# A change to a kernel

A Trainium2 kernel in raw Bass. Each change is traced through the code before it is run; then its result is given, and at the end why.

## The inputs

From the reference program:

~~~python
D_MODEL = 2048
BATCH = 1
SEQ = 256
DEPTH = 2
HEAD_DIM = 128
SB_HEADS = 6
RET_HEADS = 4
DSA_HEADS = 6
D_SB = SB_HEADS * HEAD_DIM
D_RET = RET_HEADS * HEAD_DIM
D_DSA = DSA_HEADS * HEAD_DIM
D_MIX = D_SB + D_RET + D_DSA
KV_RANK = 256
IDX_HEADS = 8
IDX_DIM = 64
IDX_SCALE = IDX_DIM ** -0.5 * IDX_HEADS ** -0.5
TOPK_MAX = 256
Q_BLOCK = 128
RET_CHUNK = 128
N_EXPERTS = 16
N_GROUPS = 4
EXPERTS_PER_GROUP = N_EXPERTS // N_GROUPS
TOP_K_EXPERTS = 2
D_FF_EXPERT = 512
LN_EPS = 1e-5
RMS_EPS = 1e-6
GN_EPS = 1e-6
DEEPNORM_ALPHA = (2 * DEPTH) ** 0.25
DEEPNORM_BETA = (8 * DEPTH) ** -0.25
SPLITS = (D_SB, D_SB, D_SB,
          D_RET, D_RET, D_RET, D_RET,
          D_DSA, KV_RANK, IDX_HEADS * IDX_DIM, IDX_DIM, IDX_HEADS)
D_IN = sum(SPLITS)
kernel_name = 'hybrid_sb_ret_dsa_grouped_moe_deepnorm'
_drawn_inputs = setup_inputs
def setup_inputs(seed: int = 0) -> dict:
    key = jax.random.key(seed)
    ks = jax.random.split(key, 16)
    f32 = jnp.float32
    nrm = lambda k, shp, sc: jax.random.normal(k, shp, f32) * sc
    return {
        'x': nrm(ks[0], (BATCH, SEQ, D_MODEL), 1.0),
        'w_in': nrm(ks[1], (DEPTH, D_MODEL, D_IN), D_MODEL ** -0.5),
        'w_kv_up': nrm(ks[2], (DEPTH, KV_RANK, DSA_HEADS * 2 * HEAD_DIM), KV_RANK ** -0.5),
        'kv_norm_g': 1.0 + nrm(ks[3], (DEPTH, KV_RANK), 0.02),
        'ret_gn_g': 1.0 + nrm(ks[4], (DEPTH, D_RET), 0.02),
        'w_o': nrm(ks[5], (DEPTH, D_MIX, D_MODEL), D_MIX ** -0.5 * DEEPNORM_BETA),
        'ln1_g': 1.0 + nrm(ks[6], (DEPTH, D_MODEL), 0.02),
        'ln1_b': nrm(ks[7], (DEPTH, D_MODEL), 0.02),
        'w_router': nrm(ks[8], (D_MODEL, N_EXPERTS), D_MODEL ** -0.5),
        'w_gate': nrm(ks[9], (DEPTH, N_EXPERTS, D_MODEL, D_FF_EXPERT), D_MODEL ** -0.5),
        'w_up': nrm(ks[10], (DEPTH, N_EXPERTS, D_MODEL, D_FF_EXPERT), D_MODEL ** -0.5),
        'w_down': nrm(ks[11], (DEPTH, N_EXPERTS, D_FF_EXPERT, D_MODEL), D_FF_EXPERT ** -0.5 * DEEPNORM_BETA),
        'ln2_g': 1.0 + nrm(ks[12], (DEPTH, D_MODEL), 0.02),
        'ln2_b': nrm(ks[13], (DEPTH, D_MODEL), 0.02),
    }
def setup_inputs(seed=0):
    import zlib
    import numpy as np
    out = dict(_drawn_inputs(seed))
    spreads = {}
    factors = {'kv_norm_g': 3.618}
    for name, (base, spread) in spreads.items():
        noise = np.random.default_rng([zlib.crc32(name.encode()), seed]).standard_normal(out[name].shape)
        drawn = base * np.exp(spread * noise) if base else spread * noise
        out[name] = __import__('jax').numpy.asarray(drawn.astype(out[name].dtype))
    for name, factor in factors.items():
        out[name] = (out[name] * factor).astype(out[name].dtype)
    return out
~~~

## The kernel

This version passes the check below. Parts that the changes do not touch are left out, as marked.

~~~python
from contextlib import ExitStack
import concourse.bass as bass
from concourse import mybir
F32 = mybir.dt.float32
I32 = mybir.dt.int32
U32 = mybir.dt.uint32
ALU = mybir.AluOpType
ACT = mybir.ActivationFunctionType
AX_X = mybir.AxisListType.X
P = 128
D_MODEL, SEQ, DEPTH = 2048, 256, 2
TILES = SEQ // P
HEAD_DIM = 128
SB_HEADS, RET_HEADS, DSA_HEADS = 6, 4, 6
KV_RANK, IDX_HEADS, IDX_DIM = 256, 8, 64
TOPK = min(256, SEQ // 4)
N_EXPERTS, N_GROUPS, D_FF = 16, 4, 512
PER_GROUP = N_EXPERTS // N_GROUPS
LN_EPS, RMS_EPS, GN_EPS = 1e-5, 1e-6, 1e-6
ALPHA = (2 * DEPTH) ** 0.25
SCALE = HEAD_DIM ** -0.5
IDX_SCALE = IDX_DIM ** -0.5 * IDX_HEADS ** -0.5
NEG = -1.0e30
TAKEN = -3.0e38
C_SBQ = 0
C_SBK = C_SBQ + SB_HEADS * HEAD_DIM
C_SBV = C_SBK + SB_HEADS * HEAD_DIM
C_RQ = C_SBV + SB_HEADS * HEAD_DIM
C_RK = C_RQ + RET_HEADS * HEAD_DIM
C_RV = C_RK + RET_HEADS * HEAD_DIM
C_RG = C_RV + RET_HEADS * HEAD_DIM
C_DQ = C_RG + RET_HEADS * HEAD_DIM
C_CKV = C_DQ + DSA_HEADS * HEAD_DIM
C_QI = C_CKV + KV_RANK
C_KI = C_QI + IDX_HEADS * IDX_DIM
C_W = C_KI + IDX_DIM
D_IN = C_W + IDX_HEADS
KT = D_MODEL // P
NW = 512
KU = 4
CHUNK_UNITS = KT // KU
RING = 8
CHUNKS = [10, 11, 9, 8, 0, 1, 2, 5, 6, 4, 7, 3]
WO_CHUNKS = D_MODEL // NW
IN_UNITS = len(CHUNKS) * CHUNK_UNITS
WO_UNITS = WO_CHUNKS * CHUNK_UNITS
EXPERT_UNITS = 3 * CHUNK_UNITS
MOE = IN_UNITS + WO_UNITS
SLOTS = P
ROWS = 2 * SEQ
COUNTS = 4 * N_EXPERTS + 2
OVER_W, OVER_X, OVER_PE, OVER_ACT, OVER_DVE, OVER_LINK = 16 * EXPERT_UNITS, 32, 10, 6, 5, 3
RT_END = 5 * D_MODEL + 8 * TILES * N_EXPERTS
PAIRS = N_EXPERTS // 2 - 1
PAIR_UNITS = 2 * EXPERT_UNITS
LAYER_UNITS = IN_UNITS + WO_UNITS + N_EXPERTS * EXPERT_UNITS
LAYER_TURNS = LAYER_UNITS // RING
FRONT_0 = MOE
FRONT_ODD = FRONT_0 + 2 * CHUNK_UNITS
BACK_EVEN = FRONT_ODD + 2 * CHUNK_UNITS
FRONT_EVEN = BACK_EVEN + CHUNK_UNITS
BACK_ODD = FRONT_EVEN + 2 * CHUNK_UNITS
LAST = PAIRS * PAIR_UNITS
BACK_LAST = BACK_EVEN + LAST + CHUNK_UNITS
TRI = 3 * P
MOST_OVERS = DEPTH * (ROWS // (SLOTS + 1))
T_ID = 0
T_SUM = T_ID + P
T_NONE = T_SUM + P
T_STRICT = T_NONE + P
T_NSTRICT = T_STRICT + P
T_CAUSAL = T_NSTRICT + P
T_DECAY = T_CAUSAL + P
T_COS = T_DECAY + RET_HEADS * TRI
T_SIN = T_COS + TILES * HEAD_DIM
T_RANK = T_SIN + TILES * HEAD_DIM
T_COLS = T_RANK + N_EXPERTS
T_SLOT = T_COLS
T_ALL = T_SLOT + SLOTS
WO_ORDER = [(n, q) for n in (0, 1) for q in (0, 3)] + [(n, q) for n in (0, 1) for q in (1, 2)]
WO_ORDER += [(n, q) for n in range(2, WO_CHUNKS) for q in (0, 3, 1, 2)]
def width(n):
    return min(NW, D_IN - n * NW)
# ... lines 84 to 134 left out
STEPS = plan()
DRAIN = {"qiT": "act", "ckvT": "dve", "kiT": "act", "idx": "act", "kv": "act", "dqT": "dve", "log": "dve",
         "pT": "act", "out": "dve", "sbT": "act", "z": "dve", "arg": "act", "sbo": "act", "rT": "dve",
         "rs": "dve", "ro": "dve", "ryT": "dve"}
FILLS = [s for s in STEPS if s[0] in DRAIN]
FILL_AT = {s: n for n, s in enumerate(FILLS)}
BANKS = 4
def reads(kind, h):
    return {"idx": [("qiT", h // 4), ("kiT", 0)], "kv": [("ckvT", 0)], "log": [("kv", h), ("dqT", h)],
            "out": [("pT", h)], "z": [("sbT", h)], "arg": [("sbT", h)], "rs": [("rT", h)],
            "sbo": [("arg", h)], "ro": [("rs", h)]}.get(kind, [])
DRAINS = {e: sum(DRAIN[s[0]] == e for s in FILLS) for e in ("act", "dve")}
DRAIN_AT = {s: sum(DRAIN[r[0]] == DRAIN[s[0]] for r in FILLS[:n + 1]) for n, s in enumerate(FILLS)}
ACT_LINKS = 16
DVE_LINKS = 164
POOL_LINKS = 7
XT_FILLS = TILES * KT // 4
NORMS = 4
(N_CKV, N_RET, N_LN1, N_LN2) = range(NORMS)
def trunk(nc, x, w_in, w_kv_up, kv_norm_g, ret_gn_g, w_o, ln1_g, ln1_b, w_router,
          w_gate, w_up, w_down, in_g, in_b, ln_cols, tables, out):
    with ExitStack() as ctx:
        def sb(name, *shape):
            return ctx.enter_context(nc.sbuf_tensor(name, [P, *shape], F32))
        def sem(name):
            return ctx.enter_context(nc.semaphore(name))
        ring = sb("ring", RING, KU, NW)
        xs = sb("xs", TILES, D_MODEL)
        xT = sb("xT", KT, SEQ)
# ... lines 164 to 167 left out
        wr = sb("wr", KT, N_EXPERTS)
# ... lines 169 to 176 left out
        st = sb("st", TILES, 4, 6)
        mv = sb("mv", TILES * RET_HEADS, 2)
        var = sb("var", TILES * RET_HEADS)
        rstd = sb("rstd", TILES * RET_HEADS)
        nt = sb("nt", TILES * RET_HEADS)
# ... lines 182 to 184 left out
        wts = sb("wts", 2, TILES)
        place = ctx.enter_context(nc.sbuf_tensor("place", [P, 2 * TILES], U32))
        overs = sb("overs", 1)
        counts = ctx.enter_context(nc.sbuf_tensor("counts", [P, COUNTS], I32))
# ... lines 189 to 196 left out
        xg = [proj[:, (2 + i) * D_MODEL:(3 + i) * D_MODEL] for i in range(2)]
# ... lines 198 to 204 left out
        yb = [yT[:, i * KT // 2:(i + 1) * KT // 2, :].rearrange("p k s -> p (k s)") for i in range(2)]
        pp = [ctx.enter_context(nc.psum_tensor(f"pp{i}", [P, NW], F32)) for i in range(4)]
        pb = [ctx.enter_context(nc.psum_tensor(f"pb{i}", [P, NW], F32)) for i in range(BANKS)]
# ... lines 208 to 216 left out
        xt_act = sem("xt_act")
        xt_dve = sem("xt_dve")
# ... lines 219 to 233 left out
        var_ready = sem("var_ready")
        root_ready = sem("root_ready")
        mix_added = sem("mix_added")
        normed = sem("normed")
# ... lines 238 to 256 left out
        back_in = [sem(f"back_in{i}") for i in range(2 * TILES)]
# ... lines 258 to 270 left out
        def freed(l, unit):
            return l * LAYER_UNITS + (RING + unit + 1)
        def wait_drained(eng, l, *steps):
            for which, semaphore in (("act", act_drained), ("dve", dve_drained)):
                at = [DRAIN_AT[s] for s in steps if DRAIN[s[0]] == which]
                if at:
                    eng.wait_ge(semaphore, l * DRAINS[which] + max(at))
        def wait_filled(eng, l, step):
            eng.wait_ge(filled, l * len(FILLS) + FILL_AT[step] + 1)
        def bank(step):
            return pb[FILL_AT[step] % BANKS]
        def wait_apart(eng, semaphore, value):
            eng.wait_ge(semaphore, value)
            eng.sem_inc(waited, 1)
        def col(c, t, n=P):
            return pr[:, t, c:c + n]
        def kvn(r):
            return cols(C_CKV + r * P)
        def cols(c):
            return pr[:, :, c:c + P]
        def xT_parts(i, f):
            t, k = f // (KT // 4), f % (KT // 4) * 4
            return [(xT[:, k + j, t * P:(t + 1) * P], pb[f % BANKS][:, j * P:(j + 1) * P],
                     ln_col[:, 2 * i, k + j:k + j + 1], ln_col[:, 2 * i + 1, k + j:k + j + 1]) for j in range(4)]
        x_sorted = nc.dram_tensor("x_sorted", (ROWS + SLOTS, D_MODEL), F32, kind="Internal").ap()
        y_sorted = nc.dram_tensor("y_sorted", (ROWS + SLOTS, D_MODEL), F32, kind="Internal").ap()
        def window(eng, e, table):
            return eng.value_load(counts[0:1, bass.ds(e + table * N_EXPERTS, 1)], min_val=0, max_val=ROWS)
        def tokens(eng, e):
            return eng.value_load(counts[0:1, bass.ds(e + N_EXPERTS, 1)], min_val=0, max_val=SEQ)
        def overs_before(eng, e):
            return eng.value_load(counts[0:1, bass.ds(e + 3 * N_EXPERTS, 1)], min_val=0, max_val=MOST_OVERS)
        def most_tokens(eng):
            return eng.value_load(counts[0:1, COUNTS - 2:COUNTS - 1], min_val=0, max_val=SEQ)
        block = ctx.enter_context(nc.Block())
        @block.sync
        def _(sp):
            for t in range(TILES):
                sp.dma_start(xs[:, t, :], x[0, t * P:(t + 1) * P, :]).then_inc(x_in[t], 16)
            sp.sem_inc(over_x, 16)
            with sp.Fori(0, DEPTH) as l:
                g = 0
                def unit(src, dst, base, g):
                    if g % RING == 0:
                        wait_apart(sp, slots_free, base + g + 1)
                    else:
                        sp.wait_ge(slots_free, base + g + 1)
                    sp.dma_start(dst, src).then_inc(unit_in[g % RING], 16)
# ... lines 319 to 329 left out
                def front(e, u, pair):
                    for i, w in enumerate((w_gate, w_up)):
                        for q in range(CHUNK_UNITS):
                            src = w[bass.ds(l * N_EXPERTS + e, 1), q * KU * P:(q + 1) * KU * P, :]
                            unit(src.rearrange("a (k p) n -> p (a k) n", p=P), ring[:, u % RING, :, :],
                                 l * LAYER_UNITS + pair * PAIR_UNITS, u)
                            u += 1
                def back(e, u, pair):
                    for c in range(WO_CHUNKS):
                        src = w_down[bass.ds(l * N_EXPERTS + e, 1), :, c * NW:(c + 1) * NW]
                        unit(src.rearrange("a (k p) n -> p (a k) n", p=P), ring[:, u % RING, :, :],
                             l * LAYER_UNITS + pair * PAIR_UNITS, u)
                        u += 1
# ... lines 343 to 353 left out
                with sp.If(most > SLOTS):
                    wait_apart(sp, slots_free, (l + 1) * LAYER_UNITS + RING)
                    wait_apart(sp, y_out, (l + 1) * (16 * N_EXPERTS) + 32)
                    with sp.Fori(0, N_EXPERTS) as e:
                        n = tokens(sp, e)
                        with sp.If(n > SLOTS):
                            m = overs_before(sp, e)
                            first = window(sp, e, 2)
                            sp.dma_start(xg[0], x_sorted[bass.ds(first, SLOTS), :]).then_inc(over_x, 16)
                            for i, w in enumerate((w_gate, w_up)):
                                for q in range(CHUNK_UNITS):
# ... lines 365 to 372 left out
                            wait_apart(sp, over_dve, (m + 1) * OVER_DVE)
                            sp.dma_start(y_sorted[bass.ds(first, SLOTS), :], yb[0]).then_inc(over_x, 16)
                            wait_apart(sp, over_w, (m + 1) * OVER_W)
                            wait_apart(sp, over_x, (m + 1) * OVER_X + 16)
            for t in range(TILES):
                sp.wait_ge(scaled, DEPTH * 2 * TILES + t + 1)
                sp.dma_start(out[0, t * P:(t + 1) * P, :], xs[:, t, :]).then_inc(out_done, 16)
            sp.wait_ge(out_done, 16 * TILES)
            sp.wait_ge(cols_in, 16 * (DEPTH + 1))
        @block.gpsimd
        def _(pool):
# ... lines 384 to 388 left out
            with pool.Fori(0, DEPTH) as l:
                def link(ins):
                    links[0] += 1
                    ins.then_inc(pool_link, 1)
                    pool.wait_ge(pool_link, l * POOL_LINKS + links[0])
                pool.wait_ge(chunk_out, l * len(CHUNKS) + 10)
                n = 0
                for c in (C_RQ, C_RK):
                    for t in range(TILES):
# ... lines 398 to 400 left out
                        half = HEAD_DIM // 2
                        def table(first, n):
                            return tab[:, first:first + n].unsqueeze(1).broadcast_to([P, RET_HEADS, n])
                        pool.tensor_tensor(a, v, table(T_COS + t * P, P), ALU.mult)
# ... lines 405 to 414 left out
                for t in range(TILES):
                    for c in range(2):
                        pool.indirect_dma_start(
                            x_sorted, bass.IndirectOffsetOnAxis(ap=place[:, c * TILES + t:c * TILES + t + 1], axis=0),
                            xs[:, t, :], None).then_inc(sorted_out, 16)
                wait_apart(pool, sorted_out, (l + 1) * 64)
                def load(e, par):
                    first = window(pool, e, 0)
                    wait_apart(pool, xw_filled, (l * N_EXPERTS + e) * 4)
                    pool.dma_start(xg[par], x_sorted[bass.ds(first, SLOTS), :]).then_inc(xg_in[par], 16)
                def store(e, par):
                    first = window(pool, e, 0)
                    n = l * N_EXPERTS + e
                    wait_apart(pool, y_copied, n * 4 + 6)
                    wait_apart(pool, y_out, n * 16 + 32)
                    pool.dma_start(y_sorted[bass.ds(first, SLOTS), :], yb[par]).then_inc(y_out, 16)
                for e in (1, 2):
                    load(e, e % 2)
# ... lines 433 to 451 left out
        def _(act):
            act.dma_start(ln_col[:, :, :], ln_cols[0]).then_inc(cols_in, 16)
            act.dma_start(ident, tables[:, T_ID:T_ID + P]).then_inc(ident_in, 16)
            act.dma_start(tab[:, P:T_COLS], tables[:, P:T_COLS]).then_inc(consts_in, 16)
            act.dma_start(wr[:, :, :], w_router.rearrange("(k p) e -> p k e", p=P)).then_inc(consts_in, 16)
            act.dma_start(ln_g, in_g[0:1].broadcast_to([P, D_MODEL])).then_inc(lnp_in, 16)
            act.dma_start(ln_b, in_b[0:1].broadcast_to([P, D_MODEL])).then_inc(lnp_in, 16)
            act.sem_inc(hT_ready, 1)
            act.sem_inc(xw_copied, 1)
            links = [0]
            with act.Fori(0, DEPTH) as l:
                def link(ins):
                    links[0] += 1
                    ins.then_inc(act_link, 1)
                    act.wait_ge(act_link, l * ACT_LINKS + links[0])
                def root(which, n):
                    act.wait_ge(var_ready, l * NORMS + which + 1)
                    link(act.activation(rstd[:, 0:n], var[:, 0:n], ACT.Ln))
                    act.activation(rstd[:, 0:n], rstd[:, 0:n], ACT.Exp, scale=-0.5).then_inc(root_ready, 1)
                def copy_xT(i):
                    act.wait_ge(cols_in, l * 16 + 16)
                    for f in range(0, XT_FILLS, 2):
                        act.wait_ge(xt_filled, l * (2 * XT_FILLS) + (i * XT_FILLS + f + 1))
                        for to, out_of, gain, bias in xT_parts(i, f):
                            last = act.activation(to, out_of, ACT.Identity, scale=gain, bias=bias)
                        last.then_inc(xt_act, 1)
                act.wait_ge(xt_filled, l * (2 * XT_FILLS) + 1)
                act.dma_start(kvup[:, :, :],
                              w_kv_up[bass.ds(l, 1)].rearrange("a (r p) n -> p (a r) n", p=P)).then_inc(layer_in, 16)
# ... lines 481 to 485 left out
                for kind, h in STEPS:
# ... lines 487 to 528 left out
                    elif kind == "z":
                        wait_filled(act, l, step)
                        link(act.activation(sba[:, h, :], bank(step)[:, 0:TRI], ACT.Abs))
                        link(act.activation(sba[:, h, :], sba[:, h, :], ACT.Exp, scale=-1.0))
                        act.activation(sba[:, h, :], sba[:, h, :], ACT.Ln, bias=1.0).then_inc(ln_ready, 1)
                    elif kind == "arg":
                        wait_filled(act, l, step)
                        act.activation(sba[:, h, :], bank(step)[:, 0:TRI], ACT.Exp).then_inc(act_drained, 1)
                    elif kind == "sbo":
                        wait_filled(act, l, step)
                        act.activation(yT[:, h, :], bank(step)[:, 0:SEQ], ACT.Copy).then_inc(act_drained, 1)
                    elif kind == "gn":
                        act.wait_ge(chunk_out, l * len(CHUNKS) + 11)
                        act.wait_ge(rot_ready, l + 1)
                        act.activation(sig_g, pr[:, :, C_RG:C_RG + RET_HEADS * P], ACT.Exp,
                                       scale=-1.0).then_inc(gexp_ready, 1)
                        root(N_RET, TILES * RET_HEADS)
                act.wait_ge(dve_drained, (l + 1) * DRAINS["dve"])
# ... lines 547 to 549 left out
                act.dma_start(slot, tables[:, T_SLOT:T_SLOT + SLOTS]).then_inc(slot_in, 16)
                root(N_LN1, TILES)
                copy_xT(1)
                act.wait_ge(scaled, l * (2 * TILES) + 2 * TILES)
                act.dma_start(ln_g, in_g[bass.ds(l + 1, 1)].broadcast_to([P, D_MODEL])).then_inc(lnp_in, 16)
                act.dma_start(ln_b, in_b[bass.ds(l + 1, 1)].broadcast_to([P, D_MODEL])).then_inc(lnp_in, 16)
                act.wait_ge(xt_act, (l + 1) * XT_FILLS)
                act.wait_ge(xt_dve, (l + 1) * XT_FILLS)
                act.dma_start(ln_col[:, :, :], ln_cols[bass.ds(l + 1, 1)].rearrange("a p i k -> p (a i) k")).then_inc(
                    cols_in, 16)
                act.wait_ge(rmax_ready, l + 1)
                act.activation(rt[:, 1], rt[:, 0], ACT.Exp).then_inc(rexp_ready, 1)
                def copy_window(e, par):
                    for f in range(4):
                        act.wait_ge(xw_filled, (l * N_EXPERTS + e) * 4 + (f + 5))
                        act.activation(xT[:, 4 * f:4 * f + 4, par * P:(par + 1) * P],
                                       pb[3][:, :].rearrange("p (k s) -> p k s", k=4), ACT.Copy).then_inc(xw_copied, 1)
                def front(e, par, u, pair, more=True):
                    if more:
                        copy_window(e + 1, 1 - par)
                    n = l * N_EXPERTS + e
                    act.wait_ge(slots_free, l * LAYER_UNITS + pair * PAIR_UNITS + (RING + u + CHUNK_UNITS))
                    act.wait_ge(hT_filled, n + 1)
                    act.activation(sg[par], pp[2 * par][:, :], ACT.Exp, scale=-1.0).then_inc(gate_exp, 1)
                def back(e, par):
                    act.wait_ge(hT_filled, l * N_EXPERTS + e + 3)
                    act.activation(hT[par], pb[0][:, :], ACT.Copy).then_inc(hT_ready, 1)
                copy_window(0, 0)
                front(0, 0, FRONT_0, 0, more=False)
# ... lines 579 to 589 left out
                with act.If(most > SLOTS):
                    with act.Fori(0, N_EXPERTS) as e:
                        n = tokens(act, e)
                        with act.If(n > SLOTS):
                            m = overs_before(act, e)
                            for f in range(4):
                                act.wait_ge(over_pe, m * OVER_PE + (f + 1))
                                act.activation(xT[:, 4 * f:4 * f + 4, 0:P],
                                               pb[3][:, :].rearrange("p (k s) -> p k s", k=4),
                                               ACT.Copy).then_inc(over_act, 1)
                            act.wait_ge(over_pe, m * OVER_PE + 5)
                            act.activation(sg[0], pp[0][:, :], ACT.Exp, scale=-1.0).then_inc(over_act, 1)
                            act.wait_ge(over_pe, m * OVER_PE + 6)
                            act.activation(hT[0], pb[0][:, :], ACT.Copy).then_inc(over_act, 1)
                root(N_LN2, TILES)
            assert links[0] == ACT_LINKS, links
        @block.tensor
        def _(pe):
            pe.sem_inc(slots_free, RING)
            pe.sem_inc(hT_filled, 2)
            pe.sem_inc(xw_filled, 4)
            pe.wait_ge(ident_in, 16)
            mm = pe.matmul
            with pe.Fori(0, DEPTH) as l:
                def transpose_x(i):
                    for f in range(XT_FILLS):
                        t, k = f // (KT // 4), f % (KT // 4) * 4
                        if k == 0:
                            pe.wait_ge(normed, l * (2 * TILES) + (i * TILES + t + 1))
                            if i == 0:
                                pe.wait_ge(x_in[t], 16)
                        if f >= BANKS:
                            pe.wait_ge((xt_act, xt_dve)[f % 2], l * XT_FILLS + ((i * XT_FILLS + f - BANKS) // 2 + 1))
                        for j in range(4):
                            last = pe.transpose(pb[f % BANKS][:, j * P:(j + 1) * P],
                                                xs[:, t, (k + j) * P:(k + j + 1) * P], ident)
                        last.then_inc(xt_filled, 1)
                def project_out(u):
                    n, q = WO_ORDER[u]
                    if n >= 2 and q == 0:
                        pe.wait_ge(mix_added, l * WO_CHUNKS + n - 1)
                    i = (IN_UNITS + u) % RING
                    pe.wait_ge(unit_in[i], l * (16 * LAYER_TURNS) + 16 * ((IN_UNITS + u) // RING + 1))
                    for t in range(TILES):
                        for kk in range(KU):
                            last = mm(pp[2 * (n % 2) + t][:, :], yT[:, q * KU + kk, t * P:(t + 1) * P],
                                      ring[:, i, kk, :], start=(q == 0 and kk == 0), stop=(q == 2 and kk == KU - 1))
                    last.then_inc(slots_free, 1)
                transpose_x(0)
                pe.wait_ge(xt_act, l * XT_FILLS + XT_FILLS // 2)
                pe.wait_ge(xt_dve, l * XT_FILLS + XT_FILLS // 2)
                for kind, h in STEPS:
                    step = (kind, h)
                    if kind in DRAIN:
                        f = FILL_AT[step]
                        wait_drained(pe, l, *FILLS[max(f - BANKS, 0):max(f - BANKS + 1, 0)], *reads(kind, h))
                        b = bank(step)
                    if kind == "proj":
                        c, q = h // CHUNK_UNITS, h % CHUNK_UNITS
                        w = width(CHUNKS[c])
                        if q == 0 and c >= 2:
                            pe.wait_ge(chunk_out, l * len(CHUNKS) + c - 1)
                        slot = h % RING
                        pe.wait_ge(unit_in[slot], l * (16 * LAYER_TURNS) + 16 * (h // RING + 1))
                        for t in range(TILES):
                            for kk in range(KU):
                                k = q * KU + kk
                                last = mm(pp[2 * (c % 2) + t][:, 0:w], xT[:, k, t * P:(t + 1) * P],
                                          ring[:, slot, kk, 0:w], start=(k == 0), stop=(k == KT - 1))
                        last.then_inc(slots_free, 1)
                    elif kind == "wo":
                        if h == 0:
# ... lines 662 to 680 left out
                    elif kind == "idx":
                        r = slice(IDX_DIM * (h % 2), IDX_DIM * (h % 2) + IDX_DIM)
                        c = C_QI + (h // 2) * P
                        mm(b[:, 0:P], pr[r, 0, c:c + P], dkv[r, 1, 0:P], start=True, stop=True)
                        mm(b[:, P:TRI], pr[r, 1, c:c + P], dkv[r, 1, 0:SEQ], start=True, stop=True).then_inc(filled, 1)
                    elif kind == "kv":
                        pe.wait_ge(layer_in, l * 48 + 48)
# ... lines 688 to 700 left out
                    elif kind == "log":
                        q = cols(C_DQ + h * P)
                        mm(b[:, 0:P], q[:, 0, :], dkv[:, h % 2, 0:P], start=True, stop=True)
                        mm(b[:, P:TRI], q[:, 1, :], dkv[:, h % 2, 0:SEQ], start=True, stop=True).then_inc(filled, 1)
                    elif kind == "pT":
                        pe.wait_ge(p_ready, l * DSA_HEADS + h + 1)
# ... lines 707 to 709 left out
                    elif kind == "out":
                        mm(b[:, 0:P], dkv[:, h % 2, 2 * P:3 * P], dp[:, h % 2, 0:P], start=True, stop=True)
                        mm(b[:, P:SEQ], dkv[:, h % 2, 2 * P:3 * P], dp[:, h % 2, P:SEQ], start=True, stop=False)
                        mm(b[:, P:SEQ], dkv[:, h % 2, 3 * P:4 * P], dp[:, h % 2, SEQ:TRI],
                           start=False, stop=True).then_inc(filled, 1)
                    elif kind in ("sbT", "rT"):
                        if kind == "sbT":
# ... lines 717 to 739 left out
                    elif kind == "sbo":
# ... lines 741 to 743 left out
                        mm(b[:, P:SEQ], col(C_SBV + h * P, 1), sba[:, h, SEQ:TRI], start=False,
                           stop=True).then_inc(filled, 1)
                    elif kind == "ro":
                        pe.wait_ge(chunk_out, l * len(CHUNKS) + 11)
# ... lines 748 to 750 left out
                        mm(b[:, P:SEQ], a[:, SEQ:TRI], col(C_RV + h * P, 1), start=False,
                           stop=True).then_inc(filled, 1)
                    elif kind == "ryT":
                        pe.wait_ge(gn_ready, l + 1)
                        for j in range(4):
                            last = pe.transpose(b[:, j * P:(j + 1) * P],
                                                ro[:, j % 2, (2 * h + j // 2) * P:(2 * h + j // 2 + 1) * P], ident)
                        last.then_inc(filled, 1)
                transpose_x(1)
                pe.wait_ge(xt_act, (l + 1) * XT_FILLS)
                pe.wait_ge(xt_dve, (l + 1) * XT_FILLS)
                for t in range(TILES):
                    for k in range(KT):
                        last = mm(pb[1][:, t * N_EXPERTS:(t + 1) * N_EXPERTS], xT[:, k, t * P:(t + 1) * P], wr[:, k, :],
                                  start=(k == 0), stop=(k == KT - 1))
                last.then_inc(route_filled, 1)
                pe.wait_ge(chosen, l + 1)
                b = pb[2]
                mm(b[:, 0:N_EXPERTS], tab[:, T_STRICT:T_STRICT + P], rt[:, 2, 0, :], start=True, stop=True)
                mm(b[:, N_EXPERTS:2 * N_EXPERTS], tab[:, T_STRICT:T_STRICT + P], rt[:, 2, 1, :], start=True, stop=True)
                mm(b[:, 2 * N_EXPERTS:3 * N_EXPERTS], tab[:, T_NONE:T_NONE + P], rt[:, 2, 0, :], start=True, stop=True)
# ... lines 772 to 775 left out
                def window_part(e, par, f):
                    n = l * N_EXPERTS + e
                    if f == 0:
                        pe.wait_ge(xg_in[par], landed(e, par))
                    pe.wait_ge(xw_copied, n * 4 + (f + 1))
                    for j in range(4):
                        k = 4 * f + j
                        last = pe.transpose(pb[3][:, j * P:(j + 1) * P], xg[par][:, k * P:(k + 1) * P], ident)
                    last.then_inc(xw_filled, 1)
                def landed(e, par):
                    if par:
                        return l * (16 * N_EXPERTS // 2) + (e - 1) * 8 + 16
                    return l * (16 * (N_EXPERTS // 2 - 1)) + e * 8
                def wait_unit(u, pair):
                    pe.wait_ge(unit_in[u % RING], l * (16 * LAYER_TURNS) + pair * (16 * PAIR_UNITS // RING)
                               + 16 * (u // RING + 1))
                def front(e, par, u, pair, more=True):
                    n = l * N_EXPERTS + e
                    pe.wait_ge(xw_copied, n * 4 + 5)
# ... lines 795 to 806 left out
                def turn(e, par):
                    n = l * N_EXPERTS + e
                    pe.wait_ge(h_ready, n + 3)
                    pe.wait_ge(hT_ready, n + 1)
                    for k in range(4):
                        last = pe.transpose(pb[0][:, k * P:(k + 1) * P], sg[par][:, k * P:(k + 1) * P], ident)
                    last.then_inc(hT_filled, 1)
                def back(e, par, u, pair):
                    n = l * N_EXPERTS + e
                    pe.wait_ge(hT_ready, n + 2)
                    for c in range(WO_CHUNKS):
                        pe.wait_ge(y_copied, n * 4 + (c + 1))
                        wait_unit(u + c, pair)
                        for k in range(KU):
                            last = mm(pb[1 + c % 2][:, :], hT[par][:, k * P:(k + 1) * P],
                                      ring[:, (u + c) % RING, k, :], start=(k == 0), stop=(k == KU - 1))
                        last.then_inc(slots_free, 1)
# ... lines 824 to 883 left out
        def _(dve):
# ... lines 885 to 889 left out
            with dve.Fori(0, DEPTH) as l:
                def link(ins, alone=False):
                    links[0] += 1
                    ins.then_inc(dve_link, 1)
                    if alone:
                        wait_apart(dve, dve_link, l * DVE_LINKS + links[0])
                    else:
                        dve.wait_ge(dve_link, l * DVE_LINKS + links[0])
                def ask_root(n, variance, eps):
                    dve.tensor_scalar(var[:, 0:n], variance, eps, None, ALU.add).then_inc(var_ready, 1)
                def take_root(which, n):
                    dve.wait_ge(root_ready, l * NORMS + which + 1)
                    link(dve.tensor_tensor(nt[:, 0:n], rstd[:, 0:n], rstd[:, 0:n], ALU.mult))
                    link(dve.tensor_tensor(nt[:, 0:n], nt[:, 0:n], var[:, 0:n], ALU.mult))
                    link(dve.tensor_scalar(nt[:, 0:n], nt[:, 0:n], -0.5, 1.5, ALU.mult, ALU.add))
                    link(dve.tensor_tensor(rstd[:, 0:n], rstd[:, 0:n], nt[:, 0:n], ALU.mult))
                def layer_norm(which):
                    for t in range(TILES):
                        last = dve.bn_aggr(mv[:, t, :], st[:, t, :, :].rearrange("p a b -> p (a b)"))
                    link(last)
                    ask_root(TILES, mv[:, 0:TILES, 1], LN_EPS)
                    take_root(which, TILES)
                    for t in range(TILES):
                        dve.tensor_scalar(xs[:, t, :], xs[:, t, :], mv[:, t, 0:1], rstd[:, t:t + 1],
                                          ALU.subtract, ALU.mult).then_inc(normed, 1)
                def scale(i):
                    dve.wait_ge(cols_in, l * 16 + 16)
                    for f in range(1, XT_FILLS, 2):
                        dve.wait_ge(xt_filled, l * (2 * XT_FILLS) + (i // TILES * XT_FILLS + f + 1))
                        for to, out_of, gain, bias in xT_parts(i // TILES, f):
                            last = dve.tensor_scalar(to, out_of, gain, bias, ALU.mult, ALU.add)
                        last.then_inc(xt_dve, 1)
                    dve.wait_ge(lnp_in, l * 64 + 16 * i + 32)
                    dve.wait_ge(normed, l * (2 * TILES) + (i + TILES))
                    for t in range(TILES):
                        link(dve.tensor_tensor(xs[:, t, :], xs[:, t, :], ln_g, ALU.mult))
                        last = dve.tensor_tensor(xs[:, t, :], xs[:, t, :], ln_b, ALU.add)
                        last.then_inc(scaled, 1)
                    dve.wait_ge(scaled, l * (2 * TILES) + (i + TILES))
                scale(0)
                dve.wait_ge(consts_in, 32)
                for kind, h in STEPS:
# ... lines 932 to 985 left out
                    elif kind == "log":
                        wait_filled(dve, l, step)
                        dve.scalar_tensor_tensor(dp[:, h % 2, :], bank(step)[:, 0:TRI], SCALE, sel[:, :],
                                                 ALU.mult, ALU.add).then_inc(dve_drained, 1)
                        wait_drained(dve, l, step)
                        for t, (a, b) in enumerate(((0, P), (P, TRI))):
# ... lines 992 to 1003 left out
                    elif kind == "z":
                        dve.wait_ge(ln_ready, l * SB_HEADS + h + 1)
                        dve.scalar_tensor_tensor(sba[:, h, :], bank(step)[:, 0:TRI], 0.0, sba[:, h, :],
                                                 ALU.max, ALU.add).then_inc(dve_drained, 1)
                        wait_drained(dve, l, step)
                        diag = sba[:, h, :].rearrange("p (b j) -> p b j", b=3)[:, 0:3:2, :]
# ... lines 1010 to 1054 left out
                for n in range(WO_CHUNKS):
# ... lines 1056 to 1061 left out
                    for t in range(TILES):
                        last = dve.bn_stats(st[:, t, n, :], xs[:, t, n * NW:(n + 1) * NW])
                link(last, alone=True)
                layer_norm(N_LN1)
                scale(TILES)
                dve.wait_ge(route_filled, l + 1)
                lg, pe_, c1, c2, c3, gr, m1, m2 = (rt[:, i] for i in range(8))
                link(dve.tensor_copy(lg, pb[1][:, 0:TILES * N_EXPERTS].rearrange("p (t e) -> p t e", t=TILES)))
                link(dve.tensor_reduce(nt[:, 0:TILES], lg, AX_X, ALU.max))
                dve.tensor_tensor(lg, lg, nt[:, 0:TILES].unsqueeze(2).broadcast_to([P, TILES, N_EXPERTS]),
                                  ALU.subtract).then_inc(rmax_ready, 1)
                dve.wait_ge(rexp_ready, l + 1)
                link(dve.tensor_reduce(nt[:, 0:TILES], pe_, AX_X, ALU.add))
                link(dve.reciprocal(nt[:, 0:TILES], nt[:, 0:TILES]))
                link(dve.tensor_tensor(pe_, pe_, nt[:, 0:TILES].unsqueeze(2).broadcast_to([P, TILES, N_EXPERTS]),
                                       ALU.mult))
                pg = pe_.rearrange("p t (g e) -> p t g e", g=N_GROUPS)
                def part(v, i):
                    return v[:, :, i * N_GROUPS:(i + 1) * N_GROUPS]
# ... lines 1081 to 1092 left out
                def best(value, order, mask, n, tmp):
                    def over(v):
                        return v.unsqueeze(2).broadcast_to([P, TILES, n])
                    link(dve.tensor_reduce(nt[:, 0:2], value, AX_X, ALU.max))
                    link(dve.tensor_tensor(mask, value, over(nt[:, 0:2]), ALU.is_equal))
                    link(dve.tensor_tensor(mask, mask, order, ALU.mult))
                    link(dve.tensor_reduce(nt[:, 2:4], mask, AX_X, ALU.max))
                    link(dve.tensor_tensor(mask, mask, over(nt[:, 2:4]), ALU.is_equal))
# ... lines 1101 to 1114 left out
                link(dve.tensor_tensor(wts[:, 1, :], nt[:, 0:2], nt[:, 2:4], ALU.mult))
                dve.tensor_tensor(c1, m1, m2, ALU.add).then_inc(chosen, 1)
                dve.wait_ge(counted, l + 1)
                cn = rt[:, 3:5].rearrange("p i t e -> p (i t e)")
                def part16(i):
                    return cn[:, i * N_EXPERTS:(i + 1) * N_EXPERTS]
# ... lines 1121 to 1152 left out
                def front(e, par, u, pair):
                    n = l * N_EXPERTS + e
                    dve.wait_ge(gate_exp, n + 1)
                    dve.tensor_scalar(sg[par], sg[par], 1.0, None, ALU.add).then_inc(moe_link, 1)
                    dve.wait_ge(moe_link, n * 3 + 1)
                    dve.reciprocal(sg[par], sg[par]).then_inc(moe_link, 1)
                    dve.wait_ge(moe_link, n * 3 + 2)
                    dve.tensor_tensor(sg[par], sg[par], pp[2 * par][:, :], ALU.mult).then_inc(moe_link, 1)
                    dve.wait_ge(moe_link, n * 3 + 3)
                    dve.wait_ge(slots_free, l * LAYER_UNITS + pair * PAIR_UNITS + (RING + u + 2 * CHUNK_UNITS))
                    dve.tensor_tensor(sg[par], sg[par], pp[2 * par + 1][:, :], ALU.mult).then_inc(h_ready, 1)
                def back(e, par, u, pair):
                    n = l * N_EXPERTS + e
                    dve.wait_ge(y_out, n * 16 + 16)
                    for c in range(4):
                        dve.wait_ge(slots_free, l * LAYER_UNITS + pair * PAIR_UNITS + (RING + u + c + 1))
                        dve.tensor_copy(yb[par][:, c * NW:(c + 1) * NW], pb[1 + c % 2][:, :]).then_inc(y_copied, 1)
                front(0, 0, FRONT_0, 0)
                dve.wait_ge(sorted_out, (l + 1) * 64)
# ... lines 1172 to 1182 left out
                with dve.If(most > SLOTS):
                    with dve.Fori(0, N_EXPERTS) as e:
                        many = tokens(dve, e)
                        with dve.If(many > SLOTS):
                            m = overs_before(dve, e)
                            dve.wait_ge(over_act, m * OVER_ACT + 5)
                            dve.tensor_scalar(sg[0], sg[0], 1.0, None, ALU.add).then_inc(over_link, 1)
                            dve.wait_ge(over_link, m * OVER_LINK + 1)
                            dve.reciprocal(sg[0], sg[0]).then_inc(over_link, 1)
                            dve.wait_ge(over_link, m * OVER_LINK + 2)
                            dve.tensor_tensor(sg[0], sg[0], pp[0][:, :], ALU.mult).then_inc(over_link, 1)
                            dve.wait_ge(over_link, m * OVER_LINK + 3)
                            dve.tensor_tensor(sg[0], sg[0], pp[1][:, :], ALU.mult).then_inc(over_dve, 1)
                            for c in range(4):
                                dve.wait_ge(over_pe, m * OVER_PE + (c + 7))
                                dve.tensor_copy(yb[0][:, c * NW:(c + 1) * NW], pb[1 + c % 2][:, :]).then_inc(over_dve, 1)
                for t in range(TILES):
                    for c in range(2):
                        dve.wait_ge(back_in[2 * t + c], (l + 1) * 16)
                        link(dve.scalar_tensor_tensor(xs[:, t, :], (xg, yb)[t][c], wts[:, c, t:t + 1], xs[:, t, :],
                                                      ALU.mult, ALU.add))
                    for n in range(WO_CHUNKS):
                        last = dve.bn_stats(st[:, t, n, :], xs[:, t, n * NW:(n + 1) * NW])
                link(last, alone=True)
                layer_norm(N_LN2)
            assert links[0] == DVE_LINKS, links
            dve.wait_ge(lnp_in, DEPTH * 64 + 32)
            dve.wait_ge(normed, DEPTH * 2 * TILES + TILES)
            for t in range(TILES):
                dve.tensor_tensor(xs[:, t, :], xs[:, t, :], ln_g, ALU.mult).then_inc(dve_link, 1)
                dve.wait_ge(dve_link, DEPTH * DVE_LINKS + t + 1)
                dve.tensor_tensor(xs[:, t, :], xs[:, t, :], ln_b, ALU.add).then_inc(scaled, 1)
def constants():
    import numpy as np
# ... lines 1217 to 1240 left out
INPUTS = ["x", "w_in", "w_kv_up", "kv_norm_g", "ret_gn_g", "w_o", "ln1_g", "ln1_b", "w_router",
          "w_gate", "w_up", "w_down"]
def norms(inputs):
    import numpy as np
    n = np.full((1, D_MODEL), 0, inputs["ln2_g"].dtype)
    in_g = np.concatenate([np.ones_like(n), inputs["ln2_g"]])
    in_b = np.concatenate([n, inputs["ln2_b"]])
    first = [np.concatenate([inputs[k], n]) for k in ("ln1_g", "ln1_b")]
    cols = np.stack([a.reshape(DEPTH + 1, KT, P).transpose(0, 2, 1) for a in (in_g, in_b, *first)], 2)
    return {"in_g": in_g, "in_b": in_b, "ln_cols": np.ascontiguousarray(cols)}
def kernel(**inputs):
# ... lines 1252 to 1257 left out
    for name in INPUTS + list(laid):
# ... lines 1259 to 1264 left out
        args[name] = nc.dram_tensor(f"in_{name}", a.shape, F32, kind="ExternalInput").ap()
    args["out"] = nc.dram_tensor("result", (1, SEQ, D_MODEL), F32, kind="ExternalOutput").ap()
# ... lines 1267 to 1270 left out
~~~

## The check

Each version is built for the chip and then run in the instruction-level simulator with its race detector on. The run must end, and the outputs must be finite and agree with the reference within bounds. A version can fail by a data race, a semaphore race, a deadlock, NaN or inf, wrong values, a read of memory that it has not written, or a refusal by the build. The simulator fills memory that was never written with NaN and refuses most reads of bytes that still belong to an earlier tile.

## Change 1, to the kernel above

~~~diff
--- before.py
+++ after.py
@@ -145,12 +145,16 @@
             "sbo": [("arg", h)], "ro": [("rs", h)]}.get(kind, [])
 DRAINS = {e: sum(DRAIN[s[0]] == e for s in FILLS) for e in ("act", "dve")}
 DRAIN_AT = {s: sum(DRAIN[r[0]] == DRAIN[s[0]] for r in FILLS[:n + 1]) for n, s in enumerate(FILLS)}
-ACT_LINKS = 16
-DVE_LINKS = 164
+ACT_LINKS = 17
+DVE_LINKS = 170
 POOL_LINKS = 7
 XT_FILLS = TILES * KT // 4
-NORMS = 4
-(N_CKV, N_RET, N_LN1, N_LN2) = range(NORMS)
+XT_BY = (("act",) * 4 + ("act", "dve") * 2, ("act", "dve") * 4)
+NORMS = 5
+(N_CKV, N_RET, N_LN1, N_LN2_0, N_LN2_1) = range(NORMS)
+def xt_count(e, i, f):
+    return sum(by == e for by in (XT_BY[0] + XT_BY[1])[:i * XT_FILLS + f + 1])
+XT_COPIES = {e: xt_count(e, 1, XT_FILLS - 1) for e in ("act", "dve")}
 def trunk(nc, x, w_in, w_kv_up, kv_norm_g, ret_gn_g, w_o, ln1_g, ln1_b, w_router,
           w_gate, w_up, w_down, in_g, in_b, ln_cols, tables, out):
     with ExitStack() as ctx:
@@ -288,6 +292,10 @@
             return cols(C_CKV + r * P)
         def cols(c):
             return pr[:, :, c:c + P]
+        def wait_xt(eng, l, i, first, last):
+            for e, semaphore in (("act", xt_act), ("dve", xt_dve)):
+                if e in XT_BY[i][first:last + 1]:
+                    eng.wait_ge(semaphore, l * XT_COPIES[e] + xt_count(e, i, last))
         def xT_parts(i, f):
             t, k = f // (KT // 4), f % (KT // 4) * 4
             return [(xT[:, k + j, t * P:(t + 1) * P], pb[f % BANKS][:, j * P:(j + 1) * P],
@@ -464,13 +472,13 @@
                     links[0] += 1
                     ins.then_inc(act_link, 1)
                     act.wait_ge(act_link, l * ACT_LINKS + links[0])
-                def root(which, n):
+                def root(which, n, first=0):
                     act.wait_ge(var_ready, l * NORMS + which + 1)
-                    link(act.activation(rstd[:, 0:n], var[:, 0:n], ACT.Ln))
-                    act.activation(rstd[:, 0:n], rstd[:, 0:n], ACT.Exp, scale=-0.5).then_inc(root_ready, 1)
+                    link(act.activation(rstd[:, first:n], var[:, first:n], ACT.Ln))
+                    act.activation(rstd[:, first:n], rstd[:, first:n], ACT.Exp, scale=-0.5).then_inc(root_ready, 1)
                 def copy_xT(i):
                     act.wait_ge(cols_in, l * 16 + 16)
-                    for f in range(0, XT_FILLS, 2):
+                    for f in [f for f in range(XT_FILLS) if XT_BY[i][f] == "act"]:
                         act.wait_ge(xt_filled, l * (2 * XT_FILLS) + (i * XT_FILLS + f + 1))
                         for to, out_of, gain, bias in xT_parts(i, f):
                             last = act.activation(to, out_of, ACT.Identity, scale=gain, bias=bias)
@@ -553,8 +561,7 @@
                 act.wait_ge(scaled, l * (2 * TILES) + 2 * TILES)
                 act.dma_start(ln_g, in_g[bass.ds(l + 1, 1)].broadcast_to([P, D_MODEL])).then_inc(lnp_in, 16)
                 act.dma_start(ln_b, in_b[bass.ds(l + 1, 1)].broadcast_to([P, D_MODEL])).then_inc(lnp_in, 16)
-                act.wait_ge(xt_act, (l + 1) * XT_FILLS)
-                act.wait_ge(xt_dve, (l + 1) * XT_FILLS)
+                wait_xt(act, l, 1, 0, XT_FILLS - 1)
                 act.dma_start(ln_col[:, :, :], ln_cols[bass.ds(l + 1, 1)].rearrange("a p i k -> p (a i) k")).then_inc(
                     cols_in, 16)
                 act.wait_ge(rmax_ready, l + 1)
@@ -601,7 +608,8 @@
                             act.activation(sg[0], pp[0][:, :], ACT.Exp, scale=-1.0).then_inc(over_act, 1)
                             act.wait_ge(over_pe, m * OVER_PE + 6)
                             act.activation(hT[0], pb[0][:, :], ACT.Copy).then_inc(over_act, 1)
-                root(N_LN2, TILES)
+                root(N_LN2_0, 1)
+                root(N_LN2_1, 2, first=1)
             assert links[0] == ACT_LINKS, links
         @block.tensor
         def _(pe):
@@ -619,7 +627,7 @@
                             if i == 0:
                                 pe.wait_ge(x_in[t], 16)
                         if f >= BANKS:
-                            pe.wait_ge((xt_act, xt_dve)[f % 2], l * XT_FILLS + ((i * XT_FILLS + f - BANKS) // 2 + 1))
+                            wait_xt(pe, l, i, f - BANKS, f - BANKS)
                         for j in range(4):
                             last = pe.transpose(pb[f % BANKS][:, j * P:(j + 1) * P],
                                                 xs[:, t, (k + j) * P:(k + j + 1) * P], ident)
@@ -636,8 +644,6 @@
                                       ring[:, i, kk, :], start=(q == 0 and kk == 0), stop=(q == 2 and kk == KU - 1))
                     last.then_inc(slots_free, 1)
                 transpose_x(0)
-                pe.wait_ge(xt_act, l * XT_FILLS + XT_FILLS // 2)
-                pe.wait_ge(xt_dve, l * XT_FILLS + XT_FILLS // 2)
                 for kind, h in STEPS:
                     step = (kind, h)
                     if kind in DRAIN:
@@ -652,6 +658,8 @@
                         slot = h % RING
                         pe.wait_ge(unit_in[slot], l * (16 * LAYER_TURNS) + 16 * (h // RING + 1))
                         for t in range(TILES):
+                            if h == 0:
+                                wait_xt(pe, l, 0, t * KT // 4, (t + 1) * KT // 4 - 1)
                             for kk in range(KU):
                                 k = q * KU + kk
                                 last = mm(pp[2 * (c % 2) + t][:, 0:w], xT[:, k, t * P:(t + 1) * P],
@@ -757,9 +765,8 @@
                                                 ro[:, j % 2, (2 * h + j // 2) * P:(2 * h + j // 2 + 1) * P], ident)
                         last.then_inc(filled, 1)
                 transpose_x(1)
-                pe.wait_ge(xt_act, (l + 1) * XT_FILLS)
-                pe.wait_ge(xt_dve, (l + 1) * XT_FILLS)
                 for t in range(TILES):
+                    wait_xt(pe, l, 1, t * KT // 4, (t + 1) * KT // 4 - 1)
                     for k in range(KT):
                         last = mm(pb[1][:, t * N_EXPERTS:(t + 1) * N_EXPERTS], xT[:, k, t * P:(t + 1) * P], wr[:, k, :],
                                   start=(k == 0), stop=(k == KT - 1))
@@ -897,12 +904,12 @@
                         dve.wait_ge(dve_link, l * DVE_LINKS + links[0])
                 def ask_root(n, variance, eps):
                     dve.tensor_scalar(var[:, 0:n], variance, eps, None, ALU.add).then_inc(var_ready, 1)
-                def take_root(which, n):
+                def take_root(which, n, first=0):
                     dve.wait_ge(root_ready, l * NORMS + which + 1)
-                    link(dve.tensor_tensor(nt[:, 0:n], rstd[:, 0:n], rstd[:, 0:n], ALU.mult))
-                    link(dve.tensor_tensor(nt[:, 0:n], nt[:, 0:n], var[:, 0:n], ALU.mult))
-                    link(dve.tensor_scalar(nt[:, 0:n], nt[:, 0:n], -0.5, 1.5, ALU.mult, ALU.add))
-                    link(dve.tensor_tensor(rstd[:, 0:n], rstd[:, 0:n], nt[:, 0:n], ALU.mult))
+                    link(dve.tensor_tensor(nt[:, first:n], rstd[:, first:n], rstd[:, first:n], ALU.mult))
+                    link(dve.tensor_tensor(nt[:, first:n], nt[:, first:n], var[:, first:n], ALU.mult))
+                    link(dve.tensor_scalar(nt[:, first:n], nt[:, first:n], -0.5, 1.5, ALU.mult, ALU.add))
+                    link(dve.tensor_tensor(rstd[:, first:n], rstd[:, first:n], nt[:, first:n], ALU.mult))
                 def layer_norm(which):
                     for t in range(TILES):
                         last = dve.bn_aggr(mv[:, t, :], st[:, t, :, :].rearrange("p a b -> p (a b)"))
@@ -914,7 +921,7 @@
                                           ALU.subtract, ALU.mult).then_inc(normed, 1)
                 def scale(i):
                     dve.wait_ge(cols_in, l * 16 + 16)
-                    for f in range(1, XT_FILLS, 2):
+                    for f in [f for f in range(XT_FILLS) if XT_BY[i // TILES][f] == "dve"]:
                         dve.wait_ge(xt_filled, l * (2 * XT_FILLS) + (i // TILES * XT_FILLS + f + 1))
                         for to, out_of, gain, bias in xT_parts(i // TILES, f):
                             last = dve.tensor_scalar(to, out_of, gain, bias, ALU.mult, ALU.add)
@@ -1196,15 +1203,28 @@
                             for c in range(4):
                                 dve.wait_ge(over_pe, m * OVER_PE + (c + 7))
                                 dve.tensor_copy(yb[0][:, c * NW:(c + 1) * NW], pb[1 + c % 2][:, :]).then_inc(over_dve, 1)
-                for t in range(TILES):
-                    for c in range(2):
-                        dve.wait_ge(back_in[2 * t + c], (l + 1) * 16)
-                        link(dve.scalar_tensor_tensor(xs[:, t, :], (xg, yb)[t][c], wts[:, c, t:t + 1], xs[:, t, :],
-                                                      ALU.mult, ALU.add))
+                def combine(t, c):
+                    dve.wait_ge(back_in[2 * t + c], (l + 1) * 16)
+                    link(dve.scalar_tensor_tensor(xs[:, t, :], (xg, yb)[t][c], wts[:, c, t:t + 1], xs[:, t, :],
+                                                  ALU.mult, ALU.add))
+                def ask_norm(t):
                     for n in range(WO_CHUNKS):
                         last = dve.bn_stats(st[:, t, n, :], xs[:, t, n * NW:(n + 1) * NW])
-                link(last, alone=True)
-                layer_norm(N_LN2)
+                    link(last, alone=True)
+                    link(dve.bn_aggr(mv[:, t, :], st[:, t, :, :].rearrange("p a b -> p (a b)")))
+                    dve.tensor_scalar(var[:, t:t + 1], mv[:, t, 1:2], LN_EPS, None, ALU.add).then_inc(var_ready, 1)
+                def take_norm(which, t):
+                    take_root(which, t + 1, first=t)
+                    dve.tensor_scalar(xs[:, t, :], xs[:, t, :], mv[:, t, 0:1], rstd[:, t:t + 1],
+                                      ALU.subtract, ALU.mult).then_inc(normed, 1)
+                combine(0, 0)
+                combine(0, 1)
+                ask_norm(0)
+                combine(1, 0)
+                take_norm(N_LN2_0, 0)
+                combine(1, 1)
+                ask_norm(1)
+                take_norm(N_LN2_1, 1)
             assert links[0] == DVE_LINKS, links
             dve.wait_ge(lnp_in, DEPTH * 64 + 32)
             dve.wait_ge(normed, DEPTH * 2 * TILES + TILES)
~~~

### Trace

1. Inventory of the diff, in order.
   - Constants: `ACT_LINKS` 16→17, `DVE_LINKS` 164→170, `NORMS` 4→5, new `XT_BY`, `xt_count`, `XT_COPIES`.
   - `wait_xt`: waits on `xt_act` and `xt_dve` by fill range.
   - `root(which, n, first=0)`: `rstd`, `var` columns, `act_link`, `root_ready`.
   - `copy_xT`: ACT's share of fills, read from `pb[f % 4]`, written to `xT`.
   - ACT wait before the `ln_col` DMA now goes through `wait_xt`.
   - Two roots at the end of ACT's layer.
   - `transpose_x`: bank reuse wait.
   - After `transpose_x(0)`: two waits removed, replaced by waits inside `proj` at `h == 0`.
   - After `transpose_x(1)`: two waits removed, replaced by a wait per `t` in the router loop, which writes `pb[1]`.
   - `take_root` by column, touching `nt`, `var`, `rstd`.
   - `scale`: DVE's share of fills.
   - Layer tail: `combine`, `ask_norm`, `take_norm` on `xs`, `st`, `mv`, `var`, `dve_link`, `var_ready`, `normed`.

2. Do the link counts agree? ACT's `root` holds one `link`. Four roots become five, so 16+1 = 17. The old DVE tail had 4 combine links, 1 for `bn_stats`, 1 for `bn_aggr` and 4 in `take_root`, making 10. The new tail has 4 combine links, 2×2 in `ask_norm` and 2×4 in `take_root`, making 16. 164+6 = 170. Both asserts hold.

3. `var_ready` gains five increments per layer: N_CKV, N_RET, N_LN1 and one from each `ask_norm`. ACT waits for `l*5+4` and `l*5+5` in the tail, and DVE waits for the same values on `root_ready`. Each semaphore has one incrementing engine, in order. Consistent.

4. What are the values of `XT_BY`? Row 0 is act for f=0,1,2,3,4,6 and dve for f=5,7. Row 1 is act for 0,2,4,6 and dve for 1,3,5,7. So `XT_COPIES` is act 10, dve 6. The loops in `copy_xT` and `scale` produce 6+4 and 2+4 increments per layer, which match.

5. `transpose_x` reuse waits. For i=0: f=4 waits for act count 1, f=5 for 2, f=6 for 3, f=7 for 4, all written by ACT's f=0..3. For i=1: f=4 waits act 6+1=7, f=5 waits dve 2+1=3, f=6 waits act 8, f=7 waits dve 4. Each new fill follows the copy of the fill four earlier in its bank. `scale(0)` still waits for f=7 (`xt_filled` l*16+8) before it multiplies `xs`, so every transpose has read `xs` by then.

6. Removed waits after `transpose_x(0)`. The old pair covered all eight copies. At `proj` 0, t=0 waits for f=0..3 (act 4) and t=1 waits for f=4..7 (act 6, dve 2). The matmuls go to `pp[2 * (c % 2) + t]`, not `pb`. Tile 0 of `xT` is f=0..3, since `t, k = f // (KT // 4), f % (KT // 4) * 4`. The columns being copied at that time are 128 to 255, other bytes. Could a fill of `pb` precede `proj` 0? The plan is left out, but each fill printed consumes projected data, so the first one should come later. Nothing is seen here.

7. Removed waits after `transpose_x(1)`. The old code waited for `xt_act` and `xt_dve` at `(l + 1) * XT_FILLS`, i.e. all eight copies of i=1, before any router matmul. Now the loop runs
   `wait_xt(pe, l, 1, t * KT // 4, (t + 1) * KT // 4 - 1)`
   followed by `mm(pb[1][:, t * N_EXPERTS:(t + 1) * N_EXPERTS], ...)`. For t=0 the range is 0..3: act is needed at l*10+8 and dve at l*6+4. Those are the copies f=0,2 and f=1,3. For the operand `xT[:, k, 0:128]` this suffices. Does it suffice for the destination?

8. The destination is `pb[1]`. Fill f=5 of i=1 was transposed into `pb[5 % 4]` = `pb[1]`, columns 0..511. Its reader is DVE in `scale(TILES)`, with `XT_BY[1][5] == "dve"`: four `tensor_scalar` reads from `xT_parts(1, 5)`, columns j*128, ending in the increment that takes `xt_dve` to l*6+5. PE's t=0 wait asks only for l*6+4, already met when f=7 was issued. So no increment by f=5's copy is waited for before the t=0 matmul.

9. Does another wait cover it? Between `transpose_x(1)` and the t=0 matmuls stands only the `wait_xt`. PE program order covers only the transposes it wrote, not DVE's reads. The l*6+6 wait comes at t=1, after 16 matmuls of t=0 have written `pb[1][:, 0:16]`. In layer 0: DVE raises `xt_dve` to 4 after f=3, PE then transposes f=7 and meets both t=0 counts if act is at 8, while DVE goes from f=3 to four operations of 128 columns on `pb[1]`. The j=0 read takes columns 0..127, which include the 0..15 that the matmul with `start=(k == 0)` overwrites. The same bytes are read and written with no order between them.

10. Timing against that order: PE has four transposes before the router, and DVE starts f=5 only after it releases f=7. The two streams run side by side. Even where the bytes differ, both touch bank 1 in all quadrants. The Trainium skill's PSUM page states that a TensorE write and a VectorE read in one bank and quadrant at the same time collide, and asks for a semaphore guard by bank. The guard is the one removed.

11. Other banks at the router: only `pb[1]` is written before t=1's wait. `pb[2]` is written after `chosen`. The fault is confined to f=5.

12. The tail of the layer. `combine` reads `xg[0]`, `xg[1]`, `yb[0]`, `yb[1]` under `back_in[0..3]`. `ask_norm(0)` waits by link for its stats, then aggregates, then writes `var[:, 0:1]`. ACT's `rstd[:, 1:2]` write is apart from DVE's column 0 work. The operands `mv[:, t, 1:2]` and `var[:, t:t + 1]` are [P, 1] SBUF slices of matching shape.

13. Early `normed`: after tile 0, `normed` is l*4+3+2, so PE may begin tile 0 of layer 1 while DVE finishes tile 1. Its first four fills go to `pb[0..3]`; DVE and ACT ended their MoE reads of those before the roots. Fill f=4 waits for tile 1's `normed`, before any projection. ACT enters the next layer only after `root(N_LN2_1, 2, first=1)`, which follows `combine(1, 1)`, so its weight DMAs cannot overtake the reads of `yb`. The final wait `DEPTH * 2 * TILES + TILES` = 10 fits eight increments and an initial two; the initial increment is in left-out lines. No fault.

14. Weighing. Counts, links and the early start of layer 1 close. The router's t=0 matmuls into `pb[1]` are unordered with DVE's f=5 copy out of `pb[1]`, on every schedule and in layer 0 already. No deadlock or build refusal precedes it. Overwritten columns could also give wrong values, but the race comes first. The forecast is a data race on PSUM bank `pb[1]`.

Verdict before the run: it fails with a data race (chance of passing: 4 in 100).

### Result

The version failed with a data race.

~~~text
PsumBankConflict: PSUM bank conflict (core 0): PE WRITE(pb1) and the earlier DVE READ(pb1) both use PSUM bank 5, partitions 0-31, and nothing orders them: the earlier instruction is DVE instruction #240 and engine PE is only synchronized with DVE instructions through #236.
Prior Instruction I-5271 : DVE TensorScalarPtr out=[dt.float32@xT_set+1920:[[4096, 128], [1, 128]]] in=[dt.float32@pb1_set+384:[[512, 128], [1, 128]], dt.float32@ln_col_set+39:[[64, 128], [1, 1]], dt.float32@ln_col_set+55:[[64, 128], [1, 1]]] op0=AluOpType.mult reverse0=False op1=AluOpType.add reverse1=False apply_transpose=False is_tensor_scalar_addr=False is_scalar_tensor_tensor=False is_tensor_tensor_scan=False negate_second_output=False  update:S[xt_dve]++1
Current Instruction I-3640 :  PE Matmult wait:S[xt_dve]>=R[PE_tmp_2812] out=[dt.float32@pb1_set:[[512, 128], [1, 16]]] in=[dt.float32@wr_set:[[256, 128], [1, 16]], dt.float32@xT_set:[[4096, 128], [1, 128]]] start_tensor_calc=True stop_tensor_calc=False tile_size=(128, 128) tile_position=(0, 0) 
~~~

## Trying a fix

Step 8 found it. The PE write is the router's first matmul into pb1. DVE #240, reading `pb1_set+384`, is the last read of fill 5; #236 ends fill 3, all that xt_dve at `l*6+4` covers. PE must wait for `l*6+5`.

~~~diff
--- before.py
+++ after.py
@@ -766,4 +766,5 @@
                         last.then_inc(filled, 1)
                 transpose_x(1)
+                wait_xt(pe, l, 1, 5, 5)
                 for t in range(TILES):
                     wait_xt(pe, l, 1, t * KT // 4, (t + 1) * KT // 4 - 1)
~~~

`wait_xt(pe, l, 1, 5, 5)` waits for xt_dve at l*6+5, the increment on fill 5's last read, before any router matmul writes pb1. DVE reaches it after a fill that PE has already issued, so no circular wait appears, and no count changes. The waits per tile remain. The printed proj waits cover all fills before the later banks are reused. What remains is a second fault, perhaps in the early start of the next layer, where left-out lines matter. Chance of passing: 88 in 100.

The patched version passed the check.

The run confirms that the added wait closes the race on `pb[1]` and that nothing it hid fails the check; the patched version was not run on a chip. The patch cures the fault. It gives up the overlap of the router's t=0 matmuls with the copy of fill 5, while those of fills 6 and 7 may still overlap. Widening the t=0 range to end at 5 would do too, with a needless wait for ACT's fill 4.

## Why change 1 failed

The Trainium skill's PSUM page gives the rule: a TensorE write and a VectorE read of one bank and quadrant need a semaphore between them, even at disjoint columns. Before the change, the wait for `xt_dve` at `(l + 1) * XT_FILLS` protected the destination bank as well as the operand. A chip can be harmed too, by a collision or by columns 0..15 overwritten before the j=0 read (not run).

The trace in hindsight. Steps 7 to 9 decided it and hold: they separate the operand's tiles from the destination bank. Step 10's "bank 1" is the tensor `pb[1]`, which the message numbers PSUM bank 5. Step 6 rested on the left-out `plan` for fills before `proj` 0, and step 13 on left-out lines for the initial `normed` count; the patched version leaves these parts unchanged and passes, so the check objects to neither. That settles nothing about the chip.

To carry over. When a full wait before a matmul is split into waits per input tile, check the destination PSUM bank as well: list every earlier read or write by another engine in the quadrants of that bank that the matmul writes, and find for each engine the wait that orders the last of them before the first matmul there.
